# A change to a kernel

A Trainium2 kernel in raw Bass. Each change is traced through the code before it is run; then its result is given, and at the end why.

## The inputs

From the reference program:

~~~python
D_MODEL = 1024
BATCH = 1
SEQ = 256
DEPTH = 2
CHUNK = 64
CONV_CH = 512
CONV_WIDTH = 3
GLA_HEADS = 4
GLA_DK = 64
GLA_DV = 128
GLA_KW = GLA_HEADS * GLA_DK
GLA_VW = GLA_HEADS * GLA_DV
GATE_RANK = 16
GATE_NORMALIZER = 16.0
GATE_LOG_MIN = -1.0
MIX_WIDTH = CONV_CH + GLA_VW
IN_WIDTH = 3 * CONV_CH + 2 * GLA_KW + 2 * GLA_VW + GATE_RANK
IN_SPLITS = (
    CONV_CH,
    2 * CONV_CH,
    3 * CONV_CH,
    3 * CONV_CH + GLA_KW,
    3 * CONV_CH + 2 * GLA_KW,
    3 * CONV_CH + 2 * GLA_KW + GLA_VW,
    3 * CONV_CH + 2 * GLA_KW + 2 * GLA_VW,
)
D_FF = 2816
N_EXPERTS = 8
TOP_K = 2
D_FF_EXPERT = 2816
N_DENSE = (DEPTH + 1) // 2
N_MOE = DEPTH // 2
DEEPNORM_ALPHA = (2.0 * DEPTH) ** 0.25
DEEPNORM_BETA = (8.0 * DEPTH) ** -0.25
LN_EPS = 1e-5
RMS_EPS = 1e-6
N_A = DEPTH // 2
N_B = DEPTH - N_A
PLE_DIM = 256
FOX_HEADS = 16
FOX_HEAD_DIM = D_MODEL // FOX_HEADS
FOX_IN = 3 * D_MODEL + FOX_HEADS
FOX_GATE_BIAS = 3.0
MLA_HEADS = 16
QK_NOPE_DIM = 128
BLOCK_Q = 128
def setup_inputs(seed=0):
    out = dict(first_inputs(seed))
    for name, value in second_inputs(seed + 1).items():
        if name != "x":
            out[name + "_2"] = value
    return out
def setup_inputs(seed=0):
    import zlib
    import numpy as np
    out = dict(_drawn_inputs(seed))
    spreads = {}
    factors = {'gk_b': 8.0,
     'gla_norm_w': 5.828,
     'ple_b_gate_2': 8.0,
     'fox_b_f_2': 44.576,
     'mla_q_norm_2': 8.0,
     'kv_norm_2': 8.0}
    for name, (base, spread) in spreads.items():
        noise = np.random.default_rng([zlib.crc32(name.encode()), seed]).standard_normal(out[name].shape)
        drawn = base * np.exp(spread * noise) if base else spread * noise
        out[name] = __import__('jax').numpy.asarray(drawn.astype(out[name].dtype))
    for name, factor in factors.items():
        out[name] = (out[name] * factor).astype(out[name].dtype)
    return out
~~~

## The kernel

This version passes the check below. Parts that the changes do not touch are left out, as marked.

~~~python
from contextlib import ExitStack
from functools import partial
import numpy as np
import concourse.bass as bass
from concourse import mybir
F32 = mybir.dt.float32
F32R = mybir.dt.float32r
U32 = mybir.dt.uint32
ALU = mybir.AluOpType
ACT = mybir.ActivationFunctionType
AX = mybir.AxisListType
P = 128
S = 256
T = S // P
D = 1024
KD = D // P
# ... lines 17 to 32 left out
FF = 2816
FU = 256
NU = FF // FU
# ... lines 36 to 44 left out
VH = 128
# ... lines 46 to 59 left out
def expert_pieces():
    order = []
# ... lines 62 to 86 left out
def mixer_loads():
    order = [(4 * (c - 2) + 2 * h, 0, ("chunk", c, h)) for c in range(8) for h in range(2)]
# ... lines 89 to 93 left out
PROBS = 4
# ... lines 95 to 157 left out
        new.g, new.tg = self.g + e.get("g", 0), self.tg + e.get("tg", 0)
# ... lines 159 to 162 left out
        new.ln, new.lo = self.ln + e.get("ln", 0), self.lo + e.get("lo", 0)
# ... lines 164 to 182 left out
def build(nc, I, out):
# ... lines 184 to 209 left out
    with ExitStack() as ctx:
        def sb(name, cols, dt=F32, rows=P):
            return ctx.enter_context(nc.sbuf_tensor(name, [rows, cols], dt))
        def sem(name):
            return ctx.enter_context(nc.semaphore(name))
        G = ctx.enter_context(nc.psum_tensor("G", [P, 2, 512], F32))
        TB = ctx.enter_context(nc.psum_tensor("TB", [P, 2, 512], F32))
# ... lines 217 to 223 left out
        sg = sb("silu_gate", T * FU)
        hbuf = sb("hidden", 2 * T * FU)
        hbuf_at = nc.sbuf_base - 4 * 2 * T * FU
# ... lines 227 to 231 left out
        rout_hi = sb("router_w_hi", KD * EXPERTS, F32R)
        rout_lo = sb("router_w_lo", KD * EXPERTS, F32R)
        crowded = sb("crowded", 1, U32)
        pack = sb("pack", 2560)
        pack_at = nc.sbuf_base - 4 * 2560
        BIG = 2 * 4096
        ARENA = BIG + 15360 + 768
        arena = sb("arena", ARENA)
# ... lines 240 to 247 stand in the diff
        packed_lo = split_tensor("packed_lo", 1024, arena_at + 4 * 7168)
        all_hi = split_tensor("all_hidden_hi", 4 * S, pack_at)
        all_lo = split_tensor("all_hidden_lo", 4 * S, pack_at + 4 * 4 * S)
        hth = split_tensor("hidden_hi", 2 * S, hT_at)
        htl = split_tensor("hidden_lo", 2 * S, hT_at + 4 * 2 * S)
        tail_hi = split_tensor("tail_hidden_hi", S, hbuf_at + 4 * T * FU)
        tail_lo = split_tensor("tail_hidden_lo", S, hbuf_at + 4 * (T * FU + S))
        piece_at = [arena_at + 4 * at for at in (*(BIG + 1024 * j for j in (6, 7, 8, 9, 10, 11, 12, 13, 2, 3, 4)), 6144)]
        w_hi = [split_tensor(f"w_hi{j}", 1024, piece_at[2 * j]) for j in range(6)]
        w_lo = [split_tensor(f"w_lo{j}", 1024, piece_at[2 * j + 1]) for j in range(6)]
# ... lines 258 to 261 left out
        kv_hi = split_tensor("latent_w_hi", KD * KV_COLS, l_at)
        kv_lo = [split_tensor("latent_w_lo0", 4 * KV_COLS, l_at + 4 * KD * KV_COLS),
                 split_tensor("latent_w_lo1", 4 * KV_COLS, arena_at + 4 * 6144)]
        gate_hi = split_tensor("gate_w_hi", 1024, arena_at + 4 * 4096)
        gate_lo = split_tensor("gate_w_lo", 1024, arena_at + 4 * 5120)
        def fox_tiles(p):
            return ([*zip(l_hi, l_lo)] + [(gate_hi, gate_lo), (o_hi[1], o_lo[1])])[p]
        def ple_tiles(p):
            return ([*zip(l_hi, l_lo)] + [(gate_hi, gate_lo), (w_hi[3], w_lo[3])]
# ... lines 271 to 388 left out
        g_done = sem("g_done")
        g_read = sem("g_read")
        t_done = sem("t_done")
        t_evac = sem("t_evac")
        acc_done = sem("acc_done")
        acc_free = sem("acc_free")
        down_used = sem("down_used")
        act_ready = sem("act_ready")
# ... lines 397 to 462 left out
        x_ready = sem("x_normed_late")
        s_attn = sem("attn_params_loaded")
        s_ple = sem("ple_params_loaded")
        ple_turned = sem("ple_embeddings_turned")
        ple_turned_read = sem("ple_embeddings_turned_read")
        s_out = sem("out_stored")
        hi_ready = sem("hi_ready")
        lo_ready = sem("lo_ready")
# ... lines 471 to 476 stand in the diff
        moe_silu = sem("moe_silu_ready")
        moe_product = sem("moe_product_ready")
        moe_turned = sem("moe_hidden_turned")
        moe_hi = sem("moe_hidden_hi_ready")
        moe_lo = sem("moe_hidden_lo_ready")
        moe_packed = sem("moe_packed_out_ready")
        moe_scattered = sem("moe_scattered")
        moe_added = sem("moe_added")
# ... lines 485 to 514 left out
        def up_pieces(c, j):
            if isinstance(c, int) and c == 0:
                return j + 1
            return c * 6 + (j - 1)
# ... lines 519 to 576 left out
        def _(sp):
# ... lines 578 to 633 left out
            def load_up(slot, gate, up, at):
                gv = wide[slot][:, :].rearrange("p (k h f) -> p k h f", k=KD, h=2)
                sp.dma_start(gv[:, :, 0], kview(gate)[:, :, bass.ds(at, FU)]).then_inc(wide_full[slot], 16)
                sp.dma_start(gv[:, :, 1], kview(up)[:, :, bass.ds(at, FU)]).then_inc(wide_full2[slot], 16)
# ... lines 638 to 640 left out
            for index, (kind, arg, n, _) in enumerate(steps):
# ... lines 642 to 659 left out
                elif kind == "ffn":
                    gate, up, dn = swiglu(arg)
# ... lines 662 to 690 left out
                elif kind == "moe":
                    gates, ups, dns = I["moe_w_gate"][0], I["moe_w_up"][0], I["moe_w_down"][0]
                    sp.wait_ge(ada_used, ADA_ROWS * DEPTH)
                    def load_piece(p, at):
# ... lines 695 to 707 left out
                        else:
                            part = (gates if what == "gate" else ups)[2 * p + e]
# ... lines 710 to 747 left out
        def _(pe):
# ... lines 749 to 759 left out
            def mm(o, lhsT, rhs, start, stop):
                return nc.tensor.matmul(o, lhsT, rhs, start=start, stop=stop, skip_group_check=True)
# ... lines 762 to 778 left out
            def attention(n, g0, tg0, norm0, scores_of, vcols, first_piece):
                filled = [j for j, _, _ in bank_filled(vcols)]
                for i in range(GROUPS + 3):
# ... lines 782 to 792 left out
                    if i >= 3:
# ... lines 794 to 803 left out
                        order = [(k, b) for k in range(len(heads)) for b in range(t + 1)] if vcols == VH else \
# ... lines 805 to 817 left out
            uhv = uh[:, :].rearrange("p (k s) -> p k s", k=KD)
# ... lines 819 to 903 left out
            def fox_head(n, turn):
                def values(t, which, q):
                    if t == 0:
                        pe.wait_ge(*((lo_ready, n.lo + q + 1) if which == "weight_low" else (hi_ready, n.lo + q + 1)))
                    if q % 2 == 0:
                        if which == "low":
                            pe.wait_ge(t_evac, n.tg - 3 + 2 * t + q // 2)
                        else:
                            pe.wait_ge(act_ready, n.act - 4 + 2 * t + q // 2 + 1)
# ... lines 913 to 933 left out
            def run_ple(n, arg, embeddings, turn):
                def gates(c, t, passes, pieces):
                    for which in passes:
                        for q in pieces:
                            p = 4 * c + q
                            pe.wait_ge(*((lo_ready, n.lo + p + 1) if which == "weight_low" else (hi_ready, n.lo + p + 1)))
                            if c == 0 and q % 2 == 0:
                                if which == "low":
                                    pe.wait_ge(t_evac, n.tg - 3 + 2 * t + q // 2)
                                else:
                                    pe.wait_ge(act_ready, n.act - 4 + 2 * t + q // 2 + 1)
# ... lines 945 to 975 left out
            def run(n, units, walk, past, first_of, last_of, fresh_acc):
                def up(j, c):
                    for q in range(4):
                        pe.wait_ge(lo_ready, past * 6 + up_pieces(c, q) + n.lo)
                        if q == 0:
                            open_g((c + past) * 2 + (n.g + 1))
                        hi = w_hi[q][:, :].rearrange("p (k c) -> p k c", k=2)
                        lo = w_lo[q][:, :].rearrange("p (k c) -> p k c", k=2)
                        for kk in range(2):
                            k = 2 * q + kk
                            for t in range(T):
                                last = mm3(G[:, t, :], uhv[:, k, tok(t)], ulv[:, k, tok(t)], hi[:, kk, :], lo[:, kk, :],
                                           k == 0, k == KD - 1)
                                if k == KD - 1:
                                    last.then_inc(g_done, 1)
                        if q < 3:
                            last.then_inc(up_used, 1)
                def down_product(j, c):
                    if j in first_of:
                        pe.wait_ge(acc_free, fresh_acc(j))
                    for f in range(2):
                        pe.wait_ge(lo_ready, past * 6 + down_pieces(c, f, units) + n.lo)
                        hi, lo = w_hi[4 + f], w_lo[4 + f]
                        for t in range(T):
                            for half in range(2):
                                cols = slice(half * 512, half * 512 + 512)
                                last = mm3(A[:, 2 * t + half, :], hthv[:, f, tok(t)], htlv[:, f, tok(t)],
                                           hi[:, cols], lo[:, cols], j in first_of and f == 0, j in last_of and f == 1)
                        last.then_inc(down_used if f else down0_used, 1)
                def last_down_product():
                    for f in range(2):
                        pe.wait_ge(lo_ready, past * 6 + down_pieces(units - 1, f, units) + n.lo)
                    for t in range(T):
# ... lines 1009 to 1013 left out
                        last.then_inc(down_used if t else down0_used, 1)
                def turn(j, c):
                    tg = (c + past) + n.tg
                    pe.wait_ge(g_read, (c + past) * 2 + (n.g + 2))
                    open_t(tg)
                    for f in range(2):
                        for t in range(T):
                            last = nc.tensor.transpose(TB[:, (n.tg + j) % 2, f * S + t * P:f * S + (t + 1) * P],
                                                       hid[:, 0, t, tok(f)], ident)
                    last.then_inc(t_done, 1)
                def step(j, c):
                    up(j, c)
                    if j:
                        pe.wait_ge(t_evac, (c + past) + n.tg)
# ... lines 1028 to 1030 left out
                pe.wait_ge(t_evac, past + (n.tg + units))
                last_down_product()
            def run_dense(n, second_half, latent, late):
                def up_part(j, c, q, t):
                    hi = w_hi[q][:, :].rearrange("p (k c) -> p k c", k=2)
                    lo = w_lo[q][:, :].rearrange("p (k c) -> p k c", k=2)
                    for kk in range(2):
                        k = 2 * q + kk
                        last = mm3(G[:, t, :], uhv[:, k, tok(t)], ulv[:, k, tok(t)], hi[:, kk, :], lo[:, kk, :],
                                   k == 0, k == KD - 1)
                    return last
                def up(j, c):
                    for q in range(4):
                        pe.wait_ge(lo_ready, up_pieces(c, q) + n.lo)
                        if q == 0:
                            open_g(c * 2 + (n.g + 1))
                        hi = w_hi[q][:, :].rearrange("p (k c) -> p k c", k=2)
                        lo = w_lo[q][:, :].rearrange("p (k c) -> p k c", k=2)
                        for kk in range(2):
                            k = 2 * q + kk
                            for t in range(T):
                                last = mm3(G[:, t, :], uhv[:, k, tok(t)], ulv[:, k, tok(t)], hi[:, kk, :], lo[:, kk, :],
                                           k == 0, k == KD - 1)
                                if k == KD - 1:
# ... lines 1055 to 1060 stand in the diff
                        k = 2 * q + kk
                        last = mm(G[:, t, :], act[:, k, tok(t)], w[:, kk, :], start and k == 0, stop and k == KD - 1)
                    return last
                def first_rounded(t, q):
                    if t == 0:
                        pe.wait_ge(hi_ready, n.lo + q + 1)
                        if q == 0:
                            open_g(n.g + 1)
                    if q % 2 == 0:
                        pe.wait_ge(act_ready, n.act - 4 + 2 * t + q // 2 + 1)
                    first_pass(t, q, uhv, w_hi, start=True)
                def first_low(t, q):
                    if q % 2 == 0:
                        pe.wait_ge(t_evac, n.tg - 3 + 2 * t + q // 2)
                    return first_pass(t, q, ulv, w_hi, stop=t == 1)
                def first_weight_low(t, q):
                    if t == 0:
                        pe.wait_ge(lo_ready, n.lo + q + 1)
                    last = first_pass(t, q, uhv, w_lo, stop=t == 0)
                    if t == 0 and q == 3:
                        last.then_inc(g_done, 1)
                def latent_product(t):
# ... lines 1083 to 1085 left out
                    for which in range(3):
                        for k in range(KD):
                            if k % 4 == 0:
                                if which == 2:
                                    pe.wait_ge(t_evac, n.tg - 3 + 2 * t + k // 4)
                                else:
                                    pe.wait_ge(act_ready, n.act - 4 + 2 * t + k // 4 + 1)
# ... lines 1093 to 1096 left out
                def first_up():
                    if latent:
                        latent_product(0)
                    for q in range(4):
                        first_rounded(0, q)
                    for q in range(4):
                        first_low(0, q)
                    for q in range(0 if latent else 2 if late else 4):
                        first_weight_low(0, q)
                    if second_half:
                        second_half()
                    if latent:
                        latent_product(1)
                        for q in range(4):
                            first_weight_low(0, q)
                    for q in range(4):
                        if late and q == 2:
                            first_weight_low(0, 2)
                            first_weight_low(0, 3)
                        first_rounded(1, q)
                        first_weight_low(1, q)
                        first_low(1, q).then_inc(g_done if q == 3 else up_used, 1)
# ... lines 1119 to 1124 left out
                def down_product(j, c):
                    if j == 0:
                        pe.wait_ge(acc_free, n.free)
                        if latent:
                            pe.wait_ge(kv_read, T)
                    for f in range(2):
                        pe.wait_ge(lo_ready, down_pieces(c, f, NU) + n.lo)
                        for t in range(T):
                            last = down_part(f, t, w_hi[4 + f], w_lo[4 + f], j == 0 and f == 0, False)
                        last.then_inc(down_used if f else down0_used, 1)
                def turn(j, c):
                    tg = c + n.tg
                    pe.wait_ge(g_read, c * 2 + (n.g + 2))
                    open_t(tg)
                    for f in range(2):
                        for t in range(T):
                            last = nc.tensor.transpose(TB[:, (n.tg + j) % 2, f * S + t * P:f * S + (t + 1) * P],
                                                       hid[:, 0, t, tok(f)], ident)
                    last.then_inc(t_done, 1)
                def turn_tile(t):
                    pe.wait_ge(g_read, (NU - 1) * 2 + (n.g + t + 1))
# ... lines 1146 to 1150 left out
                    last.then_inc(t_done, 1)
                def tail():
                    last = NU - 1
                    def up_pieces_of(t, pieces):
                        for q in pieces:
                            if t == 0:
                                pe.wait_ge(lo_ready, up_pieces(last, q) + n.lo)
# ... lines 1158 to 1162 left out
                            elif t:
                                done.then_inc(up_used, 1)
                    def last_down(f, t):
                        hi, lo = (hthv[:, f, tok(0)], htlv[:, f, tok(0)]) if t == 0 else \
                            (tail_hi[:, tok(f)], tail_lo[:, tok(f)])
                        pe.wait_ge(lo_ready, down_pieces(last, f, NU) + n.lo)
                        for half in range(2):
                            cols = slice(half * 512, half * 512 + 512)
                            done = mm3(A[:, 2 * t + half, :], hi, lo, w_hi[f][:, cols], w_lo[f][:, cols], False, f == 1)
# ... lines 1172 to 1174 left out
                    pe.wait_ge(t_evac, last + n.tg)
                    for f in range(2):
                        pe.wait_ge(lo_ready, down_pieces(last - 1, f, NU) + n.lo)
                        down_part(f, 0, w_hi[4 + f], w_lo[4 + f], False, False)
                    turn_tile(0)
                    up_pieces_of(1, range(2, 4))
                    pe.wait_ge(t_evac, n.tg + NU)
                    last_down(0, 0)
                    turn_tile(1)
                    last_down(1, 0).then_inc(tile0_summed, 1)
                    for f in range(2):
                        down_part(f, 1, w_hi[4 + f], w_lo[4 + f], False, False) \
                            .then_inc(down_used if f else down0_used, 1)
                    pe.wait_ge(t_evac, n.tg + NU + 1)
                    for f in range(2):
                        last_down(f, 1).then_inc(down_used if f else down0_used, 1)
                def step(j, c):
# ... lines 1192 to 1202 stand in the diff
                    at = PIECE_AT[kind, e, u, q]
                    pe.wait_ge(lo_ready, n.lo + p * PAIR + at + 1)
                    for kk in range(2):
                        k = 2 * q + kk
                        row = e * 1024 + k * P
                        last = mm3(G[:, bank, :], uh[:, row:row + P], ul[:, row:row + P],
                                   w_hi[at % RING][:, kk * 512:(kk + 1) * 512], w_lo[at % RING][:, kk * 512:(kk + 1) * 512],
                                   k == 0, k == KD - 1)
                    last.then_inc(moe_used, 1)
                def down_product(p, e, u, between=None):
                    pe.wait_ge(moe_lo, p * 2 * UNITS + e * UNITS + u + 1)
                    if u == 0 and p:
                        pe.wait_ge(moe_added, 2 * (2 * p + e - 1))
                    for q in range(unit_chunks(u)):
                        if between:
                            between(q)
                        at = PIECE_AT["down", e, u, q]
                        pe.wait_ge(lo_ready, n.lo + p * PAIR + at + 1)
                        for half in range(2):
                            cols = slice(half * 512, half * 512 + 512)
                            last = mm3(A[:, 2 * e + half, :], hth[:, tok(q)], htl[:, tok(q)], w_hi[at % RING][:, cols],
                                       w_lo[at % RING][:, cols], u == 0 and q == 0, u == UNITS - 1 and q == 1)
                        last.then_inc(moe_used, 1)
                def turn(p, e, u):
                    unit = p * 2 * UNITS + e * UNITS + u
                    pe.wait_ge(moe_product, unit + 1)
                    if unit > 1:
                        pe.wait_ge(moe_lo, unit - 1)
                    if e == 0 and u == 3:
                        pe.wait_ge(moe_back, p + 1)
                    for f in range(unit_chunks(u)):
                        last = nc.tensor.transpose(TB[:, unit % 2, tok(f)], gated[:, unit % 2, tok(f)], ident)
                    last.then_inc(moe_turned, 1)
# ... lines 1236 to 1336 left out
            def run_all(n, i):
# ... lines 1338 to 1347 left out
                def down_product(e, u):
                    pe.wait_ge(moe_lo, i * (2 * UNITS) + (e * UNITS + u + 1))
                    if e and u == 0:
                        pe.wait_ge(moe_added, i * 2 + 1)
                    for q in range(unit_chunks(u)):
                        at = PIECE_AT["down", e, u, q]
                        pe.wait_ge(lo_ready, i * PAIR + (n.lo + at + 1))
                        for t in range(T):
                            for half in range(2):
                                cols = slice(half * 512, half * 512 + 512)
                                rows = slice(q * S + t * P, q * S + t * P + P)
                                last = mm3(A[:, 2 * t + half, :], all_hi[:, rows], all_lo[:, rows], w_hi[at % RING][:, cols],
                                           w_lo[at % RING][:, cols], u == 0 and q == 0, u == UNITS - 1 and q == 1)
                        last.then_inc(moe_used, 1)
                def turn(e, u):
                    pe.wait_ge(moe_product, i * (2 * UNITS) + (e * UNITS + u + 1))
                    for f in range(unit_chunks(u)):
                        for t in range(T):
                            last = nc.tensor.transpose(TB[:, f // 2, (f % 2) * S + t * P:(f % 2) * S + t * P + P],
                                                       gated[:, t, tok(f)], ident)
                    last.then_inc(moe_turned, 1)
# ... lines 1369 to 1415 left out
            for index, (kind, arg, n, before) in enumerate(steps):
# ... lines 1417 to 1450 left out
                elif kind == "trs8":
# ... lines 1452 to 1454 left out
                    first = n.src - (2 if before == "mod" and index in tied else 1)
# ... lines 1456 to 1738 left out
        def _(act):
# ... lines 1740 to 1759 left out
            def attention(n, m, tg0, max0, fox):
                banks = bank_filled(FOX_D if fox else VH)
                for i in range(GROUPS + 5):
                    if 2 <= i < GROUPS + 2:
                        evac(tg0 + i - 2, pbT[:, i % 2])
                    if i < GROUPS:
# ... lines 1766 to 1768 left out
                        for k, h in enumerate(heads):
                            part = probs[:, i % PROBS, k * cols:(k + 1) * cols]
# ... lines 1771 to 1796 left out
            def rounder(n, past, third_free, by_tile=False):
                def piece(j, c, q):
# ... lines 1799 to 1810 left out
                    else:
# ... lines 1812 to 1814 left out
                        if by_tile and j == NU - 1:
                            act.wait_ge(up_used, 3 * (n.d + j) + (q - 4) + 1)
                            to = w_hi[q - 4]
                        else:
                            if n.d or j:
                                act.wait_ge(down_used if q == 5 else down0_used, (c + past) + n.d)
                            to = w_hi[q]
                    nc.scalar.activation(to[:, :], raw, ACT.Copy).then_inc(hi_ready, 1)
                return piece
            def run_packed(n, next_piece):
                def round_piece(p, at):
# ... lines 1826 to 1828 left out
                    nc.scalar.activation(w_hi[at % RING][:, :], raw, ACT.Copy).then_inc(hi_ready, 1)
                def silu(p, e, u, bank, cols):
                    unit = p * 2 * UNITS + e * UNITS + u
                    if unit:
                        act.wait_ge(moe_product, unit)
                    nc.scalar.activation(sg[:, 0:cols], G[:, bank, 0:cols], ACT.Silu).then_inc(moe_silu, 1)
                def turned(p, e, u):
                    unit = p * 2 * UNITS + e * UNITS + u
                    cols = unit_chunks(u) * P
                    act.wait_ge(moe_turned, unit + 1)
                    nc.scalar.activation(hth[:, 0:cols], TB[:, unit % 2, 0:cols], ACT.Copy).then_inc(moe_hi, 1)
# ... lines 1840 to 1895 left out
            def run_all(n, i):
                def round_piece(at):
# ... lines 1898 to 1901 left out
                    nc.scalar.activation(w_hi[at % RING][:, :], raw, ACT.Copy).then_inc(hi_ready, 1)
# ... lines 1903 to 1915 left out
                def turned(e, u):
                    act.wait_ge(moe_turned, i * (2 * UNITS) + (e * UNITS + u + 1))
                    for b in range(unit_chunks(u) // 2):
                        last = nc.scalar.activation(all_hi[:, b * 512:(b + 1) * 512], TB[:, b, :], ACT.Copy)
                    last.then_inc(moe_hi, 1)
# ... lines 1921 to 1928 left out
            def run_dense(n, tail, late):
                piece = dense_rounder(n)
                def silu(c, t):
                    act.wait_ge(g_done, c * 2 + (n.g + t + 1))
                    nc.scalar.activation(sgt[:, t, :], G[:, t, 0:FU], ACT.Silu).then_inc(act_ready, 1)
                def turned(j, c):
                    act.wait_ge(t_done, c + (n.tg + 1))
                    nc.scalar.activation(hth[:, :], TB[:, (n.tg + j) % 2, :], ACT.Copy).then_inc(act_ready, 1)
                def turned_tile(t):
                    tg = n.tg + NU - 1 + t
                    act.wait_ge(t_done, tg + 1)
# ... lines 1940 to 1942 left out
                    nc.scalar.activation(to, TB[:, tg % 2, :].rearrange("p (f s) -> p f s", f=2)[at], ACT.Copy) \
                        .then_inc(act_ready, 1)
                def step(j, c):
                    if j == 0:
# ... lines 1947 to 1950 left out
                        if late:
                            silu(c, 0)
                        silu(c, 1)
                        turned(j, c)
# ... lines 1955 to 1959 left out
                    if j == NU - 1:
                        silu(c, 0)
# ... lines 1962 to 1964 left out
                            tail(0)
                            tail(1)
                        turned_tile(0)
                        if tail:
                            tail(2)
                        silu(c, 1)
                        if tail:
                            tail(3)
                        turned_tile(1)
# ... lines 1974 to 1982 stand in the diff
                nc.scalar.activation(flat(dst), G[:, g % 2, 0:cols], ACT.Copy).then_inc(g_read, 1)
            def kv_read(n, c):
                g = n.g + 12 * c
                act.wait_ge(g_read, g)
                for h in range(8):
                    read_bank(g + h, knT[:, 8 * c + h, :], S)
                for q in range(2):
                    for t in range(T):
                        read_bank(g + 8 + 2 * q + t, vtok[:, t, (2 * c + q) * 512:(2 * c + q + 1) * 512], 512)
            def latent_squares(t):
                act.wait_ge(kv_done, t + 1)
                nc.scalar.activation(sg[:, t * KVLORA:(t + 1) * KVLORA], A[:, t, 0:KVLORA], ACT.Square,
                                     accum_out=ssq[:, t, 0:1]).then_inc(kv_squared, 1)
            def ple_piece(n, p):
                w = n.w + p // 4
                act.wait_ge((wide_full2 if p % 4 > 1 else wide_full)[w % RW], NEED_WIDE * (w // RW + 1))
                if p in (4, 5, 6):
                    act.wait_ge(down_used, n.d)
                if p == 7:
                    act.wait_ge(g_done, n.g + 2)
                nc.scalar.activation(ple_tiles(p)[0][:, :], wide[w % RW][:, p % 4 * 1024:(p % 4 + 1) * 1024], ACT.Copy) \
# ... lines 2004 to 2015 left out
            for index, (kind, arg, n, before) in enumerate(steps):
                if kind == "start":
                    act.wait_ge(c_turned, 1)
                    nc.scalar.activation(condT, TB[:, 0, 0:KD], ACT.Silu).then_inc(cond_ready, 1)
                elif kind == "ada":
                    act.wait_ge(s_low, 16 * (arg + 1))
                    nc.scalar.activation(low_hi[:, :], low_raw, ACT.Copy).then_inc(gla_low_hi, 1)
                elif kind == "modT":
                    for i in range(4):
                        act.wait_ge(mod_done, KD * arg + 2 * i + 2)
                        nc.scalar.activation(uh[:, 2 * i * S:(2 * i + 2) * S], flat(area(4096, KD, S)[:, 2 * i:2 * i + 2, :]),
                                             ACT.Copy).then_inc(mod_high, 1)
                    linear(split_early(index)[1], range(2))
                elif kind == "trs8":
# ... lines 2030 to 2038 left out
                    if next_kind == "ple":
                        act.wait_ge(ple_turned, plan[index + 1][1] + 1)
                        nc.scalar.activation(flat(pT), G[:, 1, :], ACT.Copy).then_inc(ple_turned_read, 1)
                    groups = 2
                    dst = uh[:, :].rearrange("p (k s) -> p k s", k=4 * groups)
                    for i in range(T * groups):
                        t, j = turn_order(i, groups, before)
                        act.wait_ge(t_done, n.tg + i + 1)
                        nc.scalar.activation(dst[:, 4 * j:4 * j + 4, t * P:(t + 1) * P],
                                             TB[:, (n.tg + i) % 2, :].rearrange("p (k s) -> p k s", k=4), ACT.Copy) \
                            .then_inc(act_ready, 1)
# ... lines 2050 to 2054 left out
                elif kind in ("out1", "out2"):
                    chunks = 2 if kind == "out1" else 4
                    for p in range(2, 4 * chunks):
# ... lines 2058 to 2068 left out
                        nc.scalar.activation(out_tiles(chunks, c, q)[0][:, :],
                                             wide[w % RW][:, q * 1024:(q + 1) * 1024], ACT.Copy).then_inc(hi_ready, 1)
                elif kind == "tr8":
                    if plan[index + 1][0] == "mla":
                        kv_read(n, 0)
                    for i in range(2 * T):
                        t, j = divmod(i, 2)
                        act.wait_ge(t_done, n.tg + i + 1)
                        nc.scalar.activation(uT[:, 4 * j:4 * j + 4, t * P:(t + 1) * P],
                                             TB[:, (n.tg + i) % 2, :].rearrange("p (k s) -> p k s", k=4), ACT.Copy) \
                            .then_inc(t_evac, 1)
                elif kind == "gla":
# ... lines 2081 to 2098 left out
                    nc.scalar.activation(glowT[0:RANK, :], G[0:RANK, 0, 0:S], ACT.Copy).then_inc(gla_low_T, 1)
                    for p in range(2, 24):
# ... lines 2101 to 2109 left out
                        if p == 9:
                            for bank, dst in enumerate((gqT, gkT)):
                                act.wait_ge(gla_turned, 2 * arg + bank + 1)
                                nc.scalar.activation(flat(dst), A[:, bank, :], ACT.Copy).then_inc(gla_turns, 1)
# ... lines 2114 to 2117 left out
                        if p == 21:
                            for t in range(T):
                                act.wait_ge(g_done, n.g + 8 + t + 1)
                                nc.scalar.activation(proj[:, t, C_G:C_G + VW], gla_bank(4, t), ACT.Silu).then_inc(gla_silu, 1)
                    act.wait_ge(g_done, n.g + 12)
                    if arg == 0:
                        act.wait_ge(s_rout, 16)
                        nc.scalar.activation(rout_hi[:, :], routw[:, :], ACT.Copy).then_inc(rout_hi_ready, 1)
# ... lines 2126 to 2139 left out
                elif kind == "router":
                    act.wait_ge(src_ready, n.src)
                    for t in range(T):
                        nc.scalar.activation(l_hi[t][:, :], src[:, t, :], ACT.Copy).then_inc(moe_src_hi, 1)
# ... lines 2144 to 2189 left out
                elif kind == "ple":
                    def open_gate(t, c):
                        act.wait_ge(g_read, n.g + 2 * c + t + 1)
                        half = gt[:, t, c * 512:(c + 1) * 512]
                        gate = nc.scalar.activation(half, half, ACT.Sigmoid)
# ... lines 2195 to 2298 left out
        def _(dve):
# ... lines 2300 to 2328 left out
            def attention(n, m, g0, tg0, max0, act0, fox):
                banks = bank_filled(FOX_D if fox else VH)
                mask = con[:, CONST_COLS["open"][0]:CONST_COLS["causal"][1]]
                for i in range(GROUPS + 5):
                    if i < GROUPS:
# ... lines 2334 to 2338 left out
                        part = probs[:, i % PROBS].rearrange("p (h s) -> p h s", h=len(heads))
# ... lines 2340 to 2361 left out
            def weights(j, act0):
# ... lines 2363 to 2365 left out
                part = probs[:, j % PROBS].rearrange("p (h s) -> p h s", h=size)
# ... lines 2367 to 2435 left out
            def run_packed(n, next_rest, norm):
# ... lines 2437 to 2440 left out
                def product(p, e, u, up, cols):
                    unit = p * 2 * UNITS + e * UNITS + u
                    dve.wait_ge(moe_silu, unit + 1)
                    V.scalar_tensor_tensor(out=gated[:, unit % 2, 0:cols], in0=sg[:, 0:cols], scalar=slot_w[:, e:e + 1],
                                           in1=up, op0=ALU.mult, op1=ALU.mult).then_inc(moe_product, 1)
                def turned(p, e, u):
                    unit = p * 2 * UNITS + e * UNITS + u
                    cols = unit_chunks(u) * P
                    dve.wait_ge(moe_hi, unit + 1)
                    V.tensor_tensor(htl[:, 0:cols], TB[:, unit % 2, 0:cols], hth[:, 0:cols].bitcast(F32),
                                    ALU.subtract).then_inc(moe_lo, 1)
                def add(p, e, t, bank):
                    first = p == 0 and e == 0
# ... lines 2454 to 2472 left out
                def output_low(p, e):
                    dve.wait_ge(moe_packed, 2 * p + e + 1)
                    V.tensor_tensor(packed_lo[:, :], A[:, 2 * e:2 * e + 2, :].rearrange("p h c -> p (h c)"),
                                    packed_hi[:, :].bitcast(F32), ALU.subtract).then_inc(moe_packed_lo, 1)
# ... lines 2477 to 2538 left out
            def run_all(n, i):
                def rest(at):
                    dve.wait_ge(hi_ready, i * PAIR + (n.lo + at + 1))
                    V.tensor_tensor(w_lo[at % RING][:, :], raw_piece(n, at)[0], w_hi[at % RING][:, :].bitcast(F32),
                                    ALU.subtract).then_inc(lo_ready, 1)
                def product(e, u, at, cols):
                    dve.wait_ge(moe_silu, i * (2 * UNITS) + (e * UNITS + u + 1))
                    for t in range(T):
                        last = V.scalar_tensor_tensor(out=gated[:, t, 0:cols], in0=gated[:, t, 0:cols],
                                                      scalar=route[:, t, bass.ds(i * 2 + e, 1)], in1=G[:, t, at:at + cols],
                                                      op0=ALU.mult, op1=ALU.mult)
                    last.then_inc(moe_product, 1)
                def turned(e, u):
                    dve.wait_ge(moe_hi, i * (2 * UNITS) + (e * UNITS + u + 1))
                    for b in range(unit_chunks(u) // 2):
                        cols = slice(b * 512, (b + 1) * 512)
                        last = V.tensor_tensor(all_lo[:, cols], TB[:, b, :], all_hi[:, cols].bitcast(F32), ALU.subtract)
                    last.then_inc(moe_lo, 1)
# ... lines 2557 to 2580 left out
            def run_dense(n, tail, after_first, dense, late):
                piece = resters(n, NU, 0, True)
                def product(c, t, behind=0):
                    dve.wait_ge(act_ready, c * 3 + (n.act + t + 1 + behind))
                    V.tensor_tensor(hid[:, 0, t, :], sgt[:, t, :], G[:, t, FU:2 * FU], ALU.mult).then_inc(g_read, 1)
                def turned(j, c):
                    dve.wait_ge(act_ready, c * 3 + (n.act + 3))
                    V.tensor_tensor(htl[:, :], TB[:, (n.tg + j) % 2, :], hth[:, :].bitcast(F32), ALU.subtract) \
                        .then_inc(t_evac, 1)
                def turned_tile(t):
                    tg = n.tg + NU - 1 + t
                    dve.wait_ge(act_ready, n.act + 3 * NU - 1 + 2 * t)
# ... lines 2593 to 2596 left out
                    V.tensor_tensor(lo, TB[:, tg % 2, :].rearrange("p (f s) -> p f s", f=2)[at], hi.bitcast(F32),
                                    ALU.subtract).then_inc(t_evac, 1)
                def step(j, c):
                    if j == 0:
# ... lines 2601 to 2610 left out
                        if dense:
                            for part in range(4):
                                late_norm(0, part // 2, part % 2)
# ... lines 2614 to 2618 left out
                    if j == NU - 1:
                        product(c, 0)
# ... lines 2621 to 2624 left out
                        turned_tile(0)
                        if tail:
                            tail(1)
                            tail(2)
                        product(c, 1, 1)
                        if tail:
                            tail(3)
                        turned_tile(1)
# ... lines 2633 to 2641 stand in the diff
                if kind == "ffn":
                    for k in (2 * q, 2 * q + 1):
                        resters(m, NU, 0, True)(0, 0, k)
                elif kind == "ple":
                    ple_rest(m, q)
                elif kind == "fox":
                    fox_rest(m, q)
                elif kind:
                    linear_rest(m, 0, q)
            def fox_rest(n, p):
                hi, lo = fox_tiles(p)
                dve.wait_ge(hi_ready, n.lo + p + 1)
                V.tensor_tensor(lo[:, :], wide[n.w % RW][:, p * 1024:(p + 1) * 1024], hi[:, :].bitcast(F32), ALU.subtract) \
                    .then_inc(lo_ready, 1)
            def ple_rest(n, p):
                hi, lo = ple_tiles(p)
                dve.wait_ge(hi_ready, n.lo + p + 1)
                V.tensor_tensor(lo[:, :], wide[(n.w + p // 4) % RW][:, p % 4 * 1024:(p % 4 + 1) * 1024], hi[:, :].bitcast(F32),
                                ALU.subtract).then_inc(lo_ready, 1)
            def ple_gate(n, c, t):
                dve.wait_ge(g_done, n.g + 2 * c + t + 1)
                V.tensor_tensor(gt[:, t, c * 512:(c + 1) * 512], ple_bank(n, c, t), bgate[:, c * 512:(c + 1) * 512],
                                ALU.add).then_inc(g_read, 1)
            def lower_half(kind, n, i, groups, before=None):
# ... lines 2666 to 2668 left out
                dve.wait_ge(act_ready, n.act + i + 1)
                V.tensor_tensor(lo[at], TB[:, (n.tg + i) % 2, :].rearrange("p (k s) -> p k s", k=4),
                                hi[at].bitcast(F32), ALU.subtract).then_inc(t_evac, 1)
            def modulate_turned(l):
# ... lines 2673 to 2675 left out
                V.tensor_scalar(mod_cols[:, 2:4], rows[:, 2:4], 1.0, None, ALU.add).then_inc(ada_cols, 1)
# ... lines 2677 to 2679 left out
                def times_plus(k):
                    V.tensor_scalar(whole[:, k, :].rearrange("p (t s) -> p t s", t=T),
                                    A[:, k // 4:4:2, k % 4 * P:(k % 4 + 1) * P],
                                    mod_cols[:, 2 + k // 4, k % 4:k % 4 + 1], mod_cols[:, k // 4, k % 4:k % 4 + 1],
                                    ALU.mult, ALU.add).then_inc(mod_done, 1)
# ... lines 2685 to 2696 left out
            def fold(n):
# ... lines 2698 to 2701 left out
                V.tensor_tensor(mod[:, 3, :], mod[:, 3, :], mod[:, 0, :], ALU.add).then_inc(norm_folded, 1)
                V.scalar_tensor_tensor(out=mod[:, 4, :], in0=mod[:, 4, :], scalar=1.0, in1=lnp[:, 0:D],
                                       op0=ALU.add, op1=ALU.mult).then_inc(norm_folded, 1)
            def folded(n, t, row):
# ... lines 2706 to 2709 left out
                V.scalar_tensor_tensor(out=src[:, t, :], in0=src[:, t, :], scalar=rstd[:, t, 0:1], in1=mod[:, row, :],
                                       op0=ALU.mult, op1=ALU.add).then_inc(src_ready, 2)
            def residual(arg, n, before, t):
# ... lines 2713 to 2719 left out
                if before == "ffn":
                    dve.wait_ge(*((down_used, n.d) if t else (tile0_summed, n.d // NU)))
                if how in ("mod", "gate"):
# ... lines 2723 to 2727 left out
                    else:
                        if t:
                            ple_gate(steps[index - 1][2], 1, 1)
                        dve.wait_ge(act_ready, n.act - 1 + t)
# ... lines 2732 to 2738 left out
            def moments(arg, t):
# ... lines 2740 to 2743 left out
                V.tensor_scalar(ve[:, t, 0:1], mv[:, t, 1:2], (4.0 if arg[0] == "half" else 1.0) * LN_EPS, None,
                                ALU.add).then_inc(dve_ready, 1)
            def normalize(n, t):
# ... lines 2747 to 2750 left out
                V.scalar_tensor_tensor(out=xt, in0=xt, scalar=rstd[:, t, 0:1], in1=lnp[:, D:2 * D],
                                       op0=ALU.mult, op1=ALU.add).then_inc(src_ready, 1)
# ... lines 2753 to 3141 left out
~~~

## The check

Each version is built for the chip and then run in the instruction-level simulator with its race detector on. The run must end, and the outputs must be finite and agree with the reference within bounds. A version can fail by a data race, a semaphore race, a deadlock, NaN or inf, wrong values, a read of memory that it has not written, or a refusal by the build. The simulator fills memory that was never written with NaN and refuses most reads of bytes that still belong to an earlier tile. The race detector takes semaphore waits and drains, with what follows from them, as order. Queue order serves between TensorE's matmuls and transposes, except in the row-tile case below; on another engine it does not order a compute instruction's write after an earlier compute instruction's read, whatever the distance. It also counts as data races, when nothing orders them, two engines on one PSUM bank and 32-partition quadrant, reads included; two matmuls from different row tiles of one tiling mode into one bank and quadrant; and two Pool instructions in which different Q7 cores both read or both write the same 16 partitions, the cores being counted from each operand's start partition. A wait on an engine's compute instruction covers its earlier compute instructions. Most reads of SBUF or PSUM bytes last written under another tensor's name are refused, padding included.

## Change 1, to the kernel above

~~~diff
--- before.py
+++ after.py
@@ -240,8 +240,8 @@
         arena_at = nc.sbuf_base - 4 * ARENA
         def split_tensor(name, cols, at):
             return nc.alloc_sbuf_tensor_at(name, [P, cols], F32R, offset=at)
-        uh = split_tensor("u_hi", KD * S, arena_at)
-        ul = split_tensor("u_lo", KD * S, arena_at + 4 * 2048)
+        uhl = split_tensor("u_hi_and_lo", 2 * KD * S, arena_at)
+        uh, ul = uhl[:, 0:KD * S], uhl[:, KD * S:2 * KD * S]
         pick = split_tensor("pick", 2 * S, pack_at)
         put_back = split_tensor("put_back", 2 * S, pack_at + 4 * 2 * S)
         packed_hi = split_tensor("packed_hi", 1024, pack_at + 4 * 1536)
@@ -471,6 +471,9 @@
         up_used = sem("up_used")
         down0_used = sem("down0_used")
         tile0_summed = sem("ffn_tile0_summed")
+        gate_added = sem("ffn_gate_parts_added")
+        gate_open = sem("ffn_gate_of_features_ready")
+        gated_ready = sem("ffn_gated_features_ready")
         moe_full = [sem(f"moe_full{j}") for j in range(WIDE_RING)]
         moe_down_full = [sem(f"moe_down_full{j}") for j in range(DOWN_RING)]
         moe_used = sem("moe_piece_used")
@@ -1055,6 +1058,28 @@
                                     last.then_inc(g_done, 1)
                         if q < 3:
                             last.then_inc(up_used, 1)
+                def up_by_feature(j, c):
+                    both = uhl[:, :].rearrange("p (h k s) -> p k h s", h=2, k=KD)
+                    for q in range(4):
+                        pe.wait_ge(lo_ready, up_pieces(c, q) + n.lo)
+                        order = [(kk, f, part) for kk in range(2) for f in range(2) for part in range(2)]
+                        if q == 0:
+                            pe.wait_ge(g_read, c * 2 + n.g)
+                            order.sort(key=lambda at: at[2])
+                        for at, (kk, f, part) in enumerate(order):
+                            if q == 0 and at == 4:
+                                pe.wait_ge(t_evac, 2 + n.tg)
+                            k = 2 * q + kk
+                            bank = (G, TB)[part]
+                            cols = slice(kk * 512 + part * FU + f * P, kk * 512 + part * FU + f * P + P)
+                            mm(bank[:, f, :].rearrange("p (h s) -> p h s", h=2), w_hi[q][:, cols], both[:, k], k == 0, False)
+                            last = mm(bank[:, f, 0:S], w_lo[q][:, cols], uhv[:, k, :], False, k == KD - 1)
+                            if k == KD - 1 and part:
+                                last.then_inc(g_done, 1)
+                            if k == KD - 1 and not part and f == 0:
+                                last.then_inc(t_done, 1)
+                        if q < 3:
+                            last.then_inc(up_used, 1)
                 def first_pass(t, q, act, weights, start=False, stop=False):
                     w = weights[q][:, :].rearrange("p (k c) -> p k c", k=2)
                     for kk in range(2):
@@ -1192,11 +1217,15 @@
                     if j == NU - 1:
                         tail()
                         return
-                    first_up() if j == 0 else up(j, c)
-                    if j:
-                        pe.wait_ge(t_evac, c + n.tg)
-                        down_product(j - 1, c - 1)
-                    turn(j, c)
+                    if j == 0:
+                        first_up()
+                        turn(j, c)
+                        return
+                    up(j, c) if j == 1 else up_by_feature(j, c)
+                    pe.wait_ge(t_evac, c + n.tg)
+                    down_product(j - 1, c - 1)
+                    if j == 1:
+                        turn(j, c)
                 roll(pe, NU, step)
             def run_packed(n):
                 def up_piece(p, kind, e, u, q, bank):
@@ -1974,9 +2003,24 @@
                         return
                     piece(j + 1, c + 1, 0)
                     piece(j + 1, c + 1, 1)
-                    silu(c, 0)
-                    silu(c, 1)
-                    turned(j, c)
+                    if j == 1:
+                        silu(c, 0)
+                        silu(c, 1)
+                        turned(j, c)
+                        return
+                    by_feature(c)
+                def by_feature(c):
+                    first = n.d // NU * (NU - 3) - 1
+                    act.wait_ge(g_done, c * 2 + (n.g + 2))
+                    nc.scalar.activation(sg[:, :].rearrange("p (f s) -> p f s", f=2), G[:, :, S:2 * S], ACT.Copy).then_inc(act_ready, 1)
+                    act.wait_ge(t_evac, c + n.tg)
+                    nc.scalar.activation(hbuf[:, 0:2 * S].rearrange("p (f s) -> p f s", f=2), TB[:, :, S:2 * S], ACT.Copy) \
+                        .then_inc(act_ready, 1)
+                    act.wait_ge(gate_added, c + first)
+                    nc.scalar.activation(sg[:, :], sg[:, :], ACT.Silu).then_inc(gate_open, 1)
+                    act.wait_ge(gated_ready, c + first)
+                    act.wait_ge(down_used, c + n.d)
+                    nc.scalar.activation(hth[:, :], hbuf[:, 0:2 * S], ACT.Copy).then_inc(act_ready, 1)
                 roll(act, NU, step)
             def read_bank(g, dst, cols):
                 act.wait_ge(g_done, g + 1)
@@ -2633,9 +2677,24 @@
                         return
                     piece(j + 1, c + 1, 0)
                     piece(j + 1, c + 1, 1)
-                    product(c, 0)
-                    product(c, 1)
-                    turned(j, c)
+                    if j == 1:
+                        product(c, 0)
+                        product(c, 1)
+                        turned(j, c)
+                        return
+                    by_feature(c)
+                def by_feature(c):
+                    first = n.d // NU * (NU - 3) - 1
+                    gate, up_rows = (v.rearrange("p (f s) -> p f s", f=2) for v in (sg[:, :], hbuf[:, 0:2 * S]))
+                    dve.wait_ge(act_ready, c * 3 + (n.act + 1))
+                    V.tensor_tensor(gate, G[:, :, 0:S], gate, ALU.add).then_inc(gate_added, 1)
+                    dve.wait_ge(act_ready, c * 3 + (n.act + 2))
+                    V.tensor_tensor(up_rows, TB[:, :, 0:S], up_rows, ALU.add).then_inc(g_read, 2)
+                    dve.wait_ge(gate_open, c + first)
+                    dve.wait_ge(g_read, c * 2 + (n.g + 2))
+                    V.tensor_tensor(up_rows, up_rows, gate, ALU.mult).then_inc(gated_ready, 1)
+                    dve.wait_ge(act_ready, c * 3 + (n.act + 3))
+                    V.tensor_tensor(htl[:, :], hbuf[:, 0:2 * S], hth[:, :].bitcast(F32), ALU.subtract).then_inc(t_evac, 1)
                 roll(dve, NU, step)
             def early_rest(index, q):
                 kind, m = split_early(index)
~~~

### Trace

1. The hunks in order.
- `uh` and `ul` become the two halves of one F32R tensor `uhl`, 4096 columns at `arena_at`, on the same bytes as before.
- Three new semaphores: `gate_added`, `gate_open`, `gated_ready`.
- PE `up_by_feature`: the weights become stationary. The gate goes to both `G` banks and the up rows to both `TB` banks. It touches `lo_ready`, `g_done`, `t_done`, `up_used`, `g_read` and `t_evac`.
- PE `step`: trips 2 to 9 use it and lose `turn`, with that function's `g_read` wait and `open_t`.
- ACT `by_feature`: reads `G` and `TB`, writes `sg`, `hbuf[0:512]` and `hth`.
- DVE `by_feature`: two adds, one product, and `htl`.

2. Values. A weight piece is `(k=2, c=512)`, with the gate in columns 0:256 and up in 256:512. This agrees with `product` reading `G[:, t, FU:2 * FU]`. For kk=1, part=1, f=1, `cols` is 896:1024, inside the piece.
The first `mm` streams `both[:, k]`, 2×256 columns, into one whole bank: hi·hi in 0:256 and hi·lo in 256:512. The second adds `w_lo`·`uh` into 0:256. Adding the halves gives three product terms.
The result has features on partitions and column `f*S + s`, the layout that `turn` produced with `f * S + t * P`. `down_product` therefore finds `hth` as it expects.

3. PSUM flags. Can a start flag clear an open group? By the Trainium skill, "PSUM — Partial Sum Buffer", a first matmul clears the written bits of its whole bank, on the 32-partition quadrants that it writes. Each of the four banks gets `start` once, at `k == 0`, on the 512-column matmul. The sort is by `part` only and is stable, so kk=0 precedes kk=1 for each bank. Each bank holds a single group.

4. Operands and names. The output is 512 fp32, one bank. Each DVE add has one PSUM input. `hth` is F32R written by an ACT Copy from SBUF, the form used for `w_hi`. The same PSUM page notes that trn2 reads with a later step of one bank were measured on VectorE and ScalarE in the SBUF page's list; `G[:, :, S:2 * S]` is such a step inside its own tensor row.
Writers of `uh` and `ul` now write under `uhl`, the name that `both` reads. `hbuf[0:512]` and `sg` are written by ACT in the same trip before DVE reads them. The total number of semaphores cannot be formed from the printed lines.

5. Counts per trip. `g_done` gets +2 (k=7, part=1, f=0 and 1), `t_done` +1, `up_used` +3, `act_ready` +3, `g_read` +2 and `t_evac` +1, all as before. No instruction carries two increments, since `up_used` needs q<3 and k=7 needs q=3.
The new semaphores get 8 increments per FFN (c=2..9). With n.d=0, `first` is −1 and the waits run 1..8. With n.d=11, `first` is 7 and the waits run 9..16. The printed `(tile0_summed, n.d // NU)` treats `n.d // NU` as the FFN count in the same way.
`roll` is left out. `down_product(j - 1, ...)` tests `j == 0`, so j=1 must already be a trip of its own.

6. PE overwriting banks. At c=2, `g_read >= n.g+4` follows both products of trip 1, so `G` is free. The `TB` bank of trip 1 may still be in use by `turned` of that trip. The wait `t_evac >= n.tg+2` stands at `at == 4`, the first part=1 matmul, and closes this.
At c=5 that constant wait is stale. Is `TB` then unguarded? `g_read >= n.g+10` is raised by trip 4's `up_rows` add. That add read `TB`, waited for ACT's `TB` copy, and follows the `G` add on DVE. All four earlier readers are covered by this one wait.

7. Two engines on one bank. ACT waits for `g_done >= 2c+n.g+2`, raised by the last matmul of the trip. The Trainium skill, "TensorE: Matmul & The Clock Gate", states that matmuls finish in program order, so all four banks are complete.
DVE reads `G` after `act_ready` 3c+1 and `TB` after 3c+2. ACT on `TB` overlaps only with DVE on `G`. PE meanwhile runs `down_product` into `A`. No bank is shared at once.

8. SBUF reuse.
- ACT writes `sg` at c=2 after trip 1's products: `g_read` leads through PE to `g_done`. At c=5, ACT has already waited for `gated_ready` of trip 4, which follows both the Silu and DVE's read.
- ACT writes `hbuf` behind `t_evac >= c+n.tg`. At c=2 this chains back through `t_done` to the transposes of `hid`. Later it is the previous subtraction, which itself waited for ACT's `hth` copy.
- DVE's product reads its own add behind `g_read >= 2c+n.g+2`, and the Silu behind `gate_open`.
- `hth` lost the cover of `t_done`. `down_used >= c+n.d` replaces it: `down_product(c-1)` is the c-th increment. `htl` follows through `act_ready` 3c+3.

9. Deadlock. `up_pieces` gives 11..14 for c=2 and 17..20 for c=3, so 15 and 16 are the down pieces of trip 1. In sequence they precede 17 and 18, which are `piece(j + 1, c + 1, 0)` and `1`, issued before `by_feature(2)`.
So `down_product(1)` has its weights and `t_evac >= n.tg+2` before ACT blocks on `down_used`. Pieces 19 and 20 come after `by_feature(2)`, and PE first needs them in trip 3. The chain runs forward without a cycle.

10. Hand-over to the tail, c=10. DVE's subtraction of trip 9 reads `hbuf[0:512]`, and `product(10, 0)` later writes `hid[:, 0, 0]` from the same engine. The definition of `hid` is left out; assume the two overlap. Queue order does not serve for a write after a read, and PE's wait on `t_evac >= n.tg+10` may come after tile 0's `g_done`. Is there another chain?
`up_pieces_of` waits for `lo_ready >= up_pieces(10, 3) + n.lo`, that is 62. Only pieces 59 and 60 precede `by_feature(9)` on DVE, so 62 comes after the subtraction and covers it. From there the chain is `g_done` n.g+21, `silu(10, 0)`, `act_ready` 31, then the product. The write is ordered.
`turn_tile(0)` writes `TB` behind `g_read >= n.g+21`, later than trip 9's readers. `t_done` stands at n.tg+10 after trip 9, so `turned_tile(0)` waiting for n.tg+11 gets the right transposes. The tail's opening of `G` is left out. A `g_read` wait there for n.g+19 or n.g+20 is met by the single +2 alone.

11. Weighing. The printed lines show no fault: counts, flags, layout and bank use all close. The riskiest new access is the same-engine write of `hid` at trip 10 after trip 9's read of `hbuf`. It is closed by `pe.wait_ge(lo_ready, up_pieces(last, q) + n.lo)`. Next comes the reuse of `TB`, closed from trip 3 on by `pe.wait_ge(g_read, c * 2 + n.g)`. What remains lies in unprinted lines: the semaphore total and other uses of `uh`, `ul` or `TB`. The forecast is that this version passes.

Verdict before the run: it passes the check (chance of passing: 77 in 100).

### Result

The version passed the check. It also gave the right result on a Trainium2 chip.

## Why change 1 passed

A near version read memory that it had not written, or went out of bounds:

~~~text
RuntimeError: Attempt to read data for sbuf tensor u_hi_and_lo_51 (id: 26) accessed memory that's potentially conflicting with
  - u_hi_49 (line 242, 
~~~

From that version to this one:

~~~diff
--- before.py
+++ after.py
@@ -241,7 +241,6 @@
         def split_tensor(name, cols, at):
             return nc.alloc_sbuf_tensor_at(name, [P, cols], F32R, offset=at)
-        uh = split_tensor("u_hi", KD * S, arena_at)
-        ul = split_tensor("u_lo", KD * S, arena_at + 4 * 2048)
         uhl = split_tensor("u_hi_and_lo", 2 * KD * S, arena_at)
+        uh, ul = uhl[:, 0:KD * S], uhl[:, KD * S:2 * KD * S]
         pick = split_tensor("pick", 2 * S, pack_at)
         put_back = split_tensor("put_back", 2 * S, pack_at + 4 * 2 * S)
~~~

The most fragile place was the new read `both[:, k]` in `up_by_feature`. It streams the high and low activations in one access, `uhl[:, :].rearrange("p (h k s) -> p k h s", h=2, k=KD)`. The deciding rule comes from the check: most reads of bytes last written under another tensor's name are refused.

The line `uh, ul = uhl[:, 0:KD * S], uhl[:, KD * S:2 * KD * S]` keeps this right. Writers such as `dst = uh[:, :].rearrange(...)` in `trs8` now write under `u_hi_and_lo`, columns 0:2048 and 2048:4096, which is the name that `both` reads.

The near version kept `u_hi` and `u_lo` as separate tensors and laid `u_hi_and_lo` over the same 16384 bytes per partition. Its message names this pair: a read of `u_hi_and_lo_51` conflicting with `u_hi_49`. The instruction is not named; it is likely the first `mm` with `both[:, k]`. The message is cut off, so a conflict with `u_lo` is only likely. The bytes were the same in both versions, so the refusal likely concerns the checker alone; no chip run of the near version is shown.

Bank reuse is closed by `pe.wait_ge(g_read, c * 2 + n.g)` and `pe.wait_ge(t_evac, 2 + n.tg)`.

The trace in hindsight. Step 4 decided it with "Writers of `uh` and `ul` now write under `uhl`", although step 11 ranked two other accesses as riskier.

Step 4 cites the one-bank step measurement with "The same PSUM page notes". That measurement stands in the SBUF page; the PSUM page links to its section.

The counts of steps 5, 6, 9 and 10 recount correctly.

Step 9 rested on the left-out `down_pieces` and the order of pieces. Step 10 rested on a guessed overlap of `hid` and `hbuf` and on the left-out place of piece 62. Step 5 inferred `roll`.

The pass settles the doubt about the semaphore total, and those about unprinted uses of `uh`, `ul` and `TB` on the paths that ran.

To carry over. When a change adds one tensor over the bytes of two placed tensors so that a single access can span both, check that the old names become slices of the new tensor, so that every writer writes under the name that is read.
